# A change to a kernel

A Trainium2 kernel in raw Bass. Each change is traced through the code before it is run; then its result is given, and at the end why.

## The inputs

From the reference program:

~~~python
D_MODEL = 1024
BATCH = 1
SEQ = 128
DEPTH = 2
DEC_BATCH = 1
DEC_SEQ = 1024
PAST_LEN = 128
GRID_W = 64
N_MIXERS = 2
N_HYENA = (DEPTH + 1) // 2
N_SSD = DEPTH // 2
RMS_EPS = 1e-6
HY_SHORT_W = 3
HY_EMB = 33
HY_BANDS = (HY_EMB - 1) // 2
HY_HIDDEN = 64
HY_SHORT_DECAY_FRAC = 0.3
HY_LONG_DECAY_FRAC = 1.5
HY_DECAY_TARGET = 1e-2
HY_MAX_DECAY = math.log(HY_DECAY_TARGET) / HY_SHORT_DECAY_FRAC
HY_MIN_DECAY = math.log(HY_DECAY_TARGET) / HY_LONG_DECAY_FRAC
SSD_D_INNER = 2 * D_MODEL
SSD_HEAD_DIM = 64
SSD_HEADS = SSD_D_INNER // SSD_HEAD_DIM
SSD_GROUPS = 4
SSD_STATE = 128
SSD_CONV_W = 5
SSD_CHUNK = 128
SSD_XBC = SSD_D_INNER + 2 * SSD_GROUPS * SSD_STATE
SSD_IN = SSD_D_INNER + SSD_XBC + 2 * SSD_HEADS
N_EXPERTS = 16
EXPERT_FF = 1024
EC_FACTOR = 2
kernel_name = 'hybrid_hyena_ssd_expert_choice_dit_step'
~~~

The reference program's inputs, by name, type and shape:

~~~text
x_prompt: float32 [1, 128, 1024]
x_sample: float32 [1, 1024, 1024]
state_ssd: float32 [1, 1, 2, 32, 64, 128]
c: float32 [1, 1024]
c_ctx: float32 [1024]
norm_g: float32 [2, 2, 1024]
ada_w: float32 [2, 1024, 6144]
ada_b: float32 [2, 6144]
hy_in_w: float32 [1, 1024, 3072]
hy_in_b: float32 [1, 3072]
hy_short_w: float32 [1, 3, 3072]
hy_short_b: float32 [1, 3072]
hy_f_w1: float32 [1, 33, 64]
hy_f_b1: float32 [1, 64]
hy_f_w2: float32 [1, 64, 64]
hy_f_b2: float32 [1, 64]
hy_f_w3: float32 [1, 64, 2048]
hy_f_freq: float32 [1, 64]
hy_f_bias: float32 [1, 1024]
hy_out_w: float32 [1, 1024, 1024]
ssd_in_w: float32 [1, 1024, 5184]
ssd_conv_w: float32 [1, 5, 3072]
ssd_conv_b: float32 [1, 3072]
ssd_dt_bias: float32 [1, 2, 32]
ssd_A_log: float32 [1, 2, 32]
ssd_D: float32 [1, 32]
ssd_norm_g: float32 [1, 2048]
ssd_out_w: float32 [1, 2048, 1024]
moe_router: float32 [2, 1024, 16]
moe_w_gate: float32 [2, 16, 1024, 1024]
moe_w_up: float32 [2, 16, 1024, 1024]
moe_w_down: float32 [2, 16, 1024, 1024]
final_norm_g: float32 [1024]
~~~

## The kernel

This version passes the check below. Parts that the changes do not touch are left out, as marked.

~~~python
from contextlib import ExitStack
import numpy as np
import concourse.bass as bass
from concourse import mybir
F32 = mybir.dt.float32
F32R = mybir.dt.float32r
U32 = mybir.dt.uint32
ALU = mybir.AluOpType
ACT = mybir.ActivationFunctionType
AX = mybir.AxisListType
P = 128
D = 1024
KD = D // P
TILES = 9
# ... lines 15 to 75 left out
COND_PAD = 32
class Modulation:
    def __init__(self, io, keep, ring, rows, s_in, s_acc):
        self.keep, self.ring, self.rows, self.s_in, self.s_acc = keep, ring, rows, s_in, s_acc
        self.ada = io["ada_w"].rearrange("l (u k p) n -> p l u k n", p=P, u=ADA_SLOTS)
    def load_ahead(self, sp, n):
        at, half = n * HALF, ADA_SLOTS // 2
        for v in range(2):
            us = slice(v * half, (v + 1) * half)
            sp.dma_start(self.ahead[:, n - 1, us, :, :], self.ada[:, 0, us, :, at:at + HALF]).then_inc(self.s_ahead[n - 1][v], 16)
    def load(self, sp, n):
        layer, at = n // 12, n % 12 * HALF
        for u in range(ADA_SLOTS):
            if n:
                sp.wait_ge(self.s_acc, (ADA_SLOTS * (n - 1) if n > FRONT_PIECES else 0) + u + 1)
            sp.dma_start(self.ring[:, u, :, :], self.ada[:, layer, u, :, at:at + HALF]).then_inc(self.s_in[u], 16)
    def product(self, pe, n, out):
        ahead = 1 <= n < FRONT_PIECES
        ring = self.ahead[:, n - 1, :, :, :] if ahead else self.ring
        for u in range(ADA_SLOTS):
            if not ahead:
                pe.wait_ge(self.s_in[u], 16 * (n - FRONT_PIECES + 2 if n else 1))
            elif u % 2 == 0:
                pe.wait_ge(self.s_ahead[n - 1][u // 2], 16)
            for k in range(ADA_K):
                for j in range(4):
                    ins = pe.matmul(out[32 * j:32 * j + 32, :], self.keep["cond_t"][:, u * ADA_K + k, :],
                                    ring[:, u, k, j * P:(j + 1) * P],
                                    start=(u == 0 and k == 0), stop=(u == ADA_SLOTS - 1 and k == ADA_K - 1))
            ins.then_inc(self.s_acc, 1)
    def finished(self, eng, n):
        eng.wait_ge(self.s_acc, ADA_SLOTS * (n + 1))
def row_blocks(a):
    return a.rearrange("(n j w) -> j n w", j=4, w=P)
def phase_front(nc, io, keep):
    mod = keep["modulation"]
    rows = mod.rows
    with ExitStack() as ctx:
        m = Mem(nc, ctx, "front_")
        RING = 3
        cond_rows = m.sb("cond_rows", [16, P])
        cond_t = keep["cond_t"]
        stage = m.sb("stage", [P, 4, P])
        filt = keep["filter_net"]
        filt.weights(m)
        HF = 3
        w, split = keep["hy_w"], keep["hy_split"]
        s_wh, s_wl = keep["s_hy_lead"], keep["s_hy_rest"]
        d_all = m.sb("d_all", [P, 1, HEADS])
        s_d = m.sem("d_in")
        work = keep["hyena_work"][:, :].rearrange("p (n d) -> p n d", d=D)
        xr, pos, xn, junk = work[:, 0:RING, :], work[:, 3:5, :], work[:, 5:7, :], work[:, 7, :]
        hf = m.sb("h", [P, HF, KD, P])
        st = m.sb("stats", [P, 2, 3])
        pb = keep["first_banks"]
        s_c = m.sem("cond_in")
        s_stage = m.sem("stage_in")
        s_rows0 = m.sem("rows_zero")
        s_bias = m.sem("bias_in")
        s_pad = m.sem("cond_padding_zero")
        s_ct = m.sem("cond_transposed")
        s_silu = m.sem("cond_ready")
        s_row = m.sem("piece_in_rows")
        s_dve = m.sem("dve")
        s_tr = m.sem("param_transposed")
        s_mt = m.sem("rows_transposed")
        s_done = m.sem("params_kept")
        s_gain = m.sem("gain_ready")
        s_x = [m.sem(f"x_in{b}") for b in range(RING)]
        s_pos = [m.sem(f"pos_in{b}") for b in range(2)]
        s_add = m.sem("x_added")
        s_sq = m.sem("squared")
        s_rt = m.sem("root")
        s_rc = m.sem("reciprocal")
        s_xn = m.sem("scaled")
        s_xt = m.sem("x_transposed")
        s_ea = m.sem("evicted_act")
        s_ed = m.sem("evicted_dve")
        s_hi = m.sem("leading_ready")
        s_lo = m.sem("trailing_ready")
        h_hi, h_lo = keep["h_parts"]
        PIECE_BANK = (3, 4, 3, 4)
        WEIGHTS_BEHIND = (2, 3)
        ACT_K = 5
        FIRST, SECOND = range(0, KD // 2), range(KD // 2, KD)
        THIRDS_BEHIND = {5: ((0, 0, FIRST),), 6: ((0, 0, SECOND),), 7: ((1, 0, FIRST),),
                         8: ((1, 0, SECOND), (0, 1, range(KD)), (1, 1, range(KD)))}
# ... lines 163 to 170 stand in the diff
            return keep["gain1"][:, 0, c, k:k + 1], keep["shift1"][:, 0, c, k:k + 1]
        with nc.Block() as block:
            @block.sync
            def _(sp):
                sp.dma_start(cond_rows[0:8, :], io["c_ctx"].rearrange("(k p) -> k p", p=P)).then_inc(s_c, 16)
                sp.dma_start(cond_rows[8:16, :], io["c"][0].rearrange("(k p) -> k p", p=P)).then_inc(s_c, 16)
                filt.load(sp)
                mod.load(sp, 0)
                for n in range(1, FRONT_PIECES):
                    mod.load_ahead(sp, n)
                for t in range(TILES):
                    b = t % RING
                    if t >= RING:
                        sp.wait_ge(s_xn, t - RING + 1)
                    sp.dma_start(xr[:, b, :], src(t)).then_inc(s_x[b], 16)
                    if t:
                        if t >= 3:
                            sp.wait_ge(s_add, t - 2)
                        sp.dma_start(pos[:, t % 2, :], io["pos"][(t - 1) * P:t * P, :]).then_inc(s_pos[t % 2], 16)
                    if t in WEIGHTS_BEHIND:
                        hyena_weights(sp, io, keep, t - WEIGHTS_BEHIND[0])
                hyena_weights(sp, io, keep, 2)
                mod.load(sp, FRONT_PIECES)
            @block.gpsimd
            def _(pool):
                for n, name in enumerate(("hy_f_b1", "hy_f_b2", "hy_f_freq")):
                    for half in range(2):
                        pool.dma_start(stage[F_ROW + n:F_ROW + n + 1, 3, half * HY_HID:(half + 1) * HY_HID], io[name]
                                       ).then_inc(s_stage, 16)
                for n, (source, at, cnt) in enumerate(keep["param_rows"]):
                    pool.dma_start(stage[at[1]:at[1] + cnt, at[0], :], source).then_inc(s_stage, 16)
                pool.dma_start(d_all[:, :], io["ssd_D"].partition_broadcast(P)).then_inc(s_d, 16)
            @block.scalar
            def _(act):
                def tile_stats(t):
                    b = t % 2
                    if t == 0:
                        act.wait_ge(s_x[0], 16)
                    else:
                        act.wait_ge(s_add, t)
                        act.wait_ge(s_sq, t)
                    if t >= 2:
                        act.wait_ge(s_rc, t - 1)
                    act.activation(junk, xr[:, t % RING, :], ACT.Square, accum_out=st[:, b, 0:1]).then_inc(s_sq, 1)
                    act.wait_ge(s_sq, t + 1)
                    act.activation(st[:, b, 1:2], st[:, b, 0:1], ACT.Sqrt, bias=keep["eps"][:, 0:1], scale=1.0 / D
                                   ).then_inc(s_rt, 1)
                def tile_evict(t):
                    act.wait_ge(s_xt, t + 1)
                    if t == 0:
                        act.wait_ge(s_gain, 4)
                    if t >= HF:
# ... lines 223 to 229 stand in the diff
                        act.wait_ge(filt.s_mm, 2)
                    act.wait_ge(s_ea, ACT_K * (t + 1))
                    act.wait_ge(s_ed, (KD - ACT_K) * (t + 1))
                    act.activation(h_hi[:, :, t * P:(t + 1) * P], hf[:, t % HF, :, :], ACT.Copy).then_inc(s_hi, 1)
                act.wait_ge(s_ct, 1)
                act.wait_ge(s_pad, 2)
                for c in range(2):
                    act.activation(cond_t[:, :, c], pb[:, 0, 8 * c:8 * c + 8], ACT.Silu).then_inc(s_silu, 1)
                act.wait_ge(s_rows0, 1)
                for layer in range(2):
                    for c in range(2):
                        act.dma_start(rows[c::32, layer * 12:layer * 12 + 12, :], row_blocks(io["ada_b"][layer])
                                      ).then_inc(s_bias, 16)
                filt.sine(act, 0)
                tile_stats(0)
                for t in range(TILES + 2):
                    if t + 1 < TILES:
                        tile_stats(t + 1)
                    if 1 <= t <= TILES:
                        tile_evict(t - 1)
                    if t >= 2:
                        tile_lead(t - 2)
                    if t in WEIGHTS_BEHIND:
                        q = t - WEIGHTS_BEHIND[0]
                        act.wait_ge(keep["s_hy_w"][q], 16)
                        act.activation(split[:, q, 0, :, :], w[:, q, :, :], ACT.Copy).then_inc(s_wh, 1)
            @block.tensor
            def _(pe):
# ... lines 258 to 263 stand in the diff
                pe.wait_ge(keep["s_const"], 16)
                pe.wait_ge(s_c, 32)
                pe.transpose(pb[:, 0, 0:16], cond_rows[:, :], keep["ident"][0:16, 0:16]).then_inc(s_ct, 1)
                pe.wait_ge(s_silu, 2)
                mod.product(pe, 0, pb[:, PIECE_BANK[0], 0:P])
                pe.wait_ge(s_stage, 16 * (len(keep["param_rows"]) + 6))
                for n, cnt in enumerate(keep["param_counts"]):
                    pe.transpose(pb[:, PARAM_BANK, n * P:n * P + cnt], stage[0:cnt, n, :],
                                 keep["ident"][0:cnt, 0:cnt]).then_inc(s_tr, 1)
                filt.products(pe, pb, 0)
                mod.product(pe, 1, pb[:, PIECE_BANK[1], 0:P])
                for n in range(2, FRONT_PIECES):
                    pe.wait_ge(s_row, n - 1)
                    mod.product(pe, n, pb[:, PIECE_BANK[n], 0:P])
                pe.wait_ge(s_row, FRONT_PIECES)
                for n in range(FRONT_PIECES):
                    ins = pe.transpose(pb[:, MOD_BANK, n * P:(n + 1) * P], rows[:, n, :], keep["ident"][:, :])
                ins.then_inc(s_mt, 1)
                filt.products(pe, pb, 1)
# ... lines 283 to 293 stand in the diff
                        for q, piece, ks in THIRDS_BEHIND[t]:
                            project(q, piece, ks)
            @block.vector
            def _(dve):
                ch = Chain(dve, s_dve)
                dve.memset(cond_t[:, :, :], 0.0).then_inc(s_pad, 1)
                dve.memset(rows[:, :, :], 0.0).then_inc(s_rows0, 1)
                ch.link(dve.memset(keep["eps"][:, :], EPS))
                dve.memset(st[:, :, :], 0.0).then_inc(s_pad, 1)
                def piece(n):
                    mod.finished(dve, n)
                    dve.tensor_tensor(rows[:, n, :], pb[:, PIECE_BANK[n], 0:P], rows[:, n, :], ALU.add).then_inc(s_row, 1)
                def tile_position(t):
                    b = t % RING
                    if 0 < t < TILES:
                        dve.wait_ge(s_x[b], 16 * (t // RING + 1))
                        dve.wait_ge(s_pos[t % 2], 16 * ((t + 1) // 2))
                        dve.tensor_tensor(xr[:, b, :], xr[:, b, :], pos[:, t % 2, :], ALU.add).then_inc(s_add, 1)
                def tile_scale(t):
                    b = t % 2
                    dve.wait_ge(s_rt, t + 1)
                    dve.reciprocal(st[:, b, 2:3], st[:, b, 1:2]).then_inc(s_rc, 1)
                    dve.wait_ge(s_rc, t + 1)
                    if t >= 2:
                        dve.wait_ge(s_xt, t - 1)
                    dve.tensor_scalar(xn[:, b, :], xr[:, t % RING, :], st[:, b, 2:3], None, ALU.mult).then_inc(s_xn, 1)
                def tile_evict(t):
                    dve.wait_ge(s_xt, t + 1)
                    if t >= HF:
# ... lines 323 to 329 stand in the diff
                    dve.tensor_tensor(h_lo[:, :, t * P:(t + 1) * P], hf[:, t % HF, :, :],
                                      h_hi[:, :, t * P:(t + 1) * P].bitcast(F32), ALU.subtract).then_inc(s_lo, 1)
                dve.wait_ge(s_bias, 64)
                piece(0)
                dve.wait_ge(s_tr, 4)
                for n, cnt in enumerate(keep["param_counts"]):
                    dve.tensor_copy(keep["prm"][:, n, 0:cnt], pb[:, PARAM_BANK, n * P:n * P + cnt]).then_inc(s_done, 1)
                dve.wait_ge(s_done, 4)
                filt.angles(dve, pb, 0)
                piece(1)
                piece(2)
                piece(3)
                dve.wait_ge(s_d, 16)
                for h in range(2):
                    dve.tensor_copy(keep["d_skip"][h * HEAD:(h + 1) * HEAD, :], d_all[h * HEAD:(h + 1) * HEAD, 0, h::2])
                tile_position(1)
                dve.wait_ge(s_mt, 1)
                turned = pb[:, MOD_BANK, :].rearrange("p (n j w) -> p n j w", n=FRONT_PIECES, j=4)
                for c in range(2):
                    modulation_columns(dve, keep, 0, c, slice(0, KD), turned[:, 0:2, :, c], turned[:, 2:4, :, c], s_gain)
                dve.wait_ge(s_gain, 4)
                for t in range(TILES + 3):
                    if t:
                        tile_position(t + 1)
                    if t < TILES:
                        tile_scale(t)
                    if t >= 3:
                        tile_rest(t - 3)
                    if 1 <= t <= TILES:
                        tile_evict(t - 1)
                    if t - 1 in WEIGHTS_BEHIND:
                        q = t - 1 - WEIGHTS_BEHIND[0]
                        dve.wait_ge(s_wh, q + 1)
                        dve.tensor_tensor(split[:, q, 1, :, :], w[:, q, :, :], split[:, q, 0, :, :].bitcast(F32),
                                          ALU.subtract).then_inc(s_wl, 1)
                    if t == 0:
                        filt.first_angle(dve, pb, 1)
def modulation_columns(dve, keep, layer, c, ks, shift, scale, s_gain):
    if shift is not None:
        dve.tensor_copy(keep["shift1"][:, layer, c, ks].rearrange("p (n j) -> p n j", j=4), shift).then_inc(s_gain, 1)
    if scale is not None:
        gains = keep["prm"][:, 3, layer * KD + ks.start:layer * KD + ks.stop]
        dve.scalar_tensor_tensor(keep["gain1"][:, layer, c, ks].rearrange("p (n j) -> p n j", j=4), scale, 1.0,
                                 gains.rearrange("p (n j) -> p n j", j=4), ALU.add, ALU.mult).then_inc(s_gain, 1)
def phase_norm(nc, io, keep, layer):
    x_rows = io["x_dram"].rearrange("(t p) d -> t p d", p=P)
    with ExitStack() as ctx:
        m = Mem(nc, ctx, f"norm{layer}_")
        RING = 4
        xr = m.sb("x", [P, RING, D])
        xn = m.sb("xn", [P, 2, D])
        junk = m.sb("junk", [P, D])
        HF = 3
        hf = m.sb("h", [P, HF, KD, P])
        w, split, wdt, dt_split = keep["ssd_w"], keep["ssd_split"], keep["ssd_wdt"], keep["ssd_dt_split"]
        s_wh, s_wl, s_dts = keep["s_ssd_lead"], keep["s_ssd_rest"], keep["s_ssd_dt_split"]
        LOADS_BEHIND, DT_SPLIT_AT, SPLIT_AT = RING + 1, 3, 4
        FIRST, SECOND = range(0, KD // 2), range(KD // 2, KD)
        THIRDS_BEHIND = {5: ((None, 0, FIRST),), 6: ((None, 0, SECOND),), 7: ((0, 0, FIRST),),
                         8: ((0, 0, SECOND), (None, 1, range(KD)), (0, 1, range(KD)))}
        st = m.sb("stats", [P, 2, 3])
        pb = keep["ssd_banks"]
        s_x = [m.sem(f"x_in{b}") for b in range(RING)]
        s_warm = m.sem("root_table_in")
        s_sq = m.sem("squared")
        s_rt = m.sem("root")
        s_rc = m.sem("reciprocal")
        s_xn = m.sem("scaled")
        s_tr = m.sem("transposed")
        s_ea = m.sem("evicted_act")
        s_ed = m.sem("evicted_dve")
        s_hi = m.sem("leading_ready")
        s_lo = m.sem("trailing_ready")
        h_hi, h_lo = keep["h_parts"]
        def turned(t, k):
            return pb[:, ((6, 7), (2, 5))[t % 2][k // 4], (k % 4) * P:(k % 4 + 1) * P]
        def args(t, k):
            c = CTX if t == 0 else LATENT
            return keep["gain1"][:, layer, c, k:k + 1], keep["shift1"][:, layer, c, k:k + 1]
        with nc.Block() as block:
            @block.sync
            def _(sp):
                for t in range(TILES):
                    b = t % RING
                    if t >= RING:
                        sp.wait_ge(s_xn, t - RING + 1)
                    sp.dma_start(xr[:, b, :], x_rows[t]).then_inc(s_x[b], 16)
                    if t == LOADS_BEHIND:
                        ssd_first(sp, io, keep)
            @block.scalar
            def _(act):
                def tile_stats(t):
                    b = t % 2
                    act.wait_ge(s_x[t % RING], 16 * (t // RING + 1))
                    if t:
                        act.wait_ge(s_sq, t)
                    if t >= 2:
                        act.wait_ge(s_rc, t - 1)
                    act.activation(junk[:, :], xr[:, t % RING, :], ACT.Square, accum_out=st[:, b, 0:1]).then_inc(s_sq, 1)
                    act.wait_ge(s_sq, t + 1)
                    act.activation(st[:, b, 1:2], st[:, b, 0:1], ACT.Sqrt, bias=keep["eps"][:, 0:1], scale=1.0 / D
                                   ).then_inc(s_rt, 1)
                def tile_evict(t):
                    act.wait_ge(s_tr, t + 1)
                    if t >= HF:
                        act.wait_ge(s_lo, t - HF + 1)
                    for k in range(0, 4):
                        gain, shift = args(t, k)
                        act.activation(hf[:, t % HF, k, :], turned(t, k),
                                       ACT.Identity, bias=shift, scale=gain).then_inc(s_ea, 1)
                def tile_lead(t):
                    act.wait_ge(s_ea, 4 * t + 4)
                    act.wait_ge(s_ed, 4 * t + 4)
                    act.activation(h_hi[:, :, t * P:(t + 1) * P], hf[:, t % HF, :, :], ACT.Copy).then_inc(s_hi, 1)
# ... lines 444 to 460 left out
            def _(pe):
                def project(q, piece, ks):
# ... lines 463 to 466 left out
                    pe.wait_ge(s_lo, 3 * piece + 3)
# ... lines 468 to 471 left out
                for t in range(TILES):
                    pe.wait_ge(s_xn, t + 1)
                    if t >= 2:
                        pe.wait_ge(s_ea, 4 * (t - 1))
                        pe.wait_ge(s_ed, 4 * (t - 1))
# ... lines 477 to 484 left out
            def _(dve):
# ... lines 486 to 493 left out
                def tile_evict(t):
                    dve.wait_ge(s_tr, t + 1)
                    if t >= HF:
                        dve.wait_ge(s_lo, t - HF + 1)
                    for k in range(4, KD):
                        gain, shift = args(t, k)
                        dve.tensor_scalar(hf[:, t % HF, k, :], turned(t, k),
                                          gain, shift, ALU.mult, ALU.add).then_inc(s_ed, 1)
                def tile_rest(t):
                    dve.wait_ge(s_hi, t + 1)
                    dve.tensor_tensor(h_lo[:, :, t * P:(t + 1) * P], hf[:, t % HF, :, :],
                                      h_hi[:, :, t * P:(t + 1) * P].bitcast(F32), ALU.subtract).then_inc(s_lo, 1)
                for t in range(TILES + 3):
                    if t < TILES:
                        tile_scale(t)
                    if t >= 3:
                        tile_rest(t - 3)
                    if 1 <= t <= TILES:
                        tile_evict(t - 1)
                    if t == DT_SPLIT_AT + 1:
                        dve.wait_ge(s_dts, 1)
                        dve.tensor_tensor(dt_split[:, 1, :, :], wdt[:, :, :], dt_split[:, 0, :, :].bitcast(F32), ALU.subtract
                                          ).then_inc(s_dts, 1)
                    if t == SPLIT_AT + 1:
                        dve.wait_ge(s_wh, 1)
                        dve.tensor_tensor(split[:, 0, 1, :, :], w[:, 0, :, :], split[:, 0, 0, :, :].bitcast(F32),
                                          ALU.subtract).then_inc(s_wl, 1)
# ... lines 521 to 525 left out
def phase_hyena_in(nc, io, keep):
    mod = keep["modulation"]
    rows = mod.rows
    with ExitStack() as ctx:
# ... lines 530 to 532 left out
        filt = keep["filter_net"]
# ... lines 534 to 540 left out
        s_hi, s_lo = keep["s_hy_lead"], keep["s_hy_rest"]
# ... lines 542 to 562 left out
        def bank(q):
# ... lines 564 to 568 left out
        def piece_out(q):
            return pb[:, bank(q), THIRD:HALF]
        def turned_out(q):
            return pb[:, bank(q) + 1, THIRD:HALF]
# ... lines 573 to 575 left out
        with nc.Block() as block:
            @block.sync
            def _(sp):
# ... lines 579 to 589 left out
                for q in range(HY_TILES):
                    if q + 3 < HY_TILES:
                        sp.wait_ge(s_lo, q + 1)
# ... lines 593 to 607 left out
            def _(pe):
                def project(q):
                    pe.wait_ge(s_lo, q + 1)
# ... lines 611 to 613 left out
                    product3(pe, lambda piece: pb[:, bank(q) + piece, 0:THIRD],
# ... lines 615 to 642 left out
            def _(act):
                def evict(q):
# ... lines 645 to 654 left out
                    act.activation(pad[:, pd, 1:1 + CTX_ROWS], pb[:, bank(q), 0:CTX_ROWS], ACT.Identity, bias=bias)
                    act.activation(pad[:, pd, LAT_AT + 1:THIRD + 3], pb[:, bank(q), CTX_ROWS:THIRD], ACT.Identity, bias=bias)
                    act.activation(pad[:, pd, THIRD + 3:GAPPED + 1].rearrange("p (a c) -> p a c", c=THIRD),
                                   pb[:, bank(q) + 1:bank(q) + 3, 0:THIRD], ACT.Identity, bias=bias).then_inc(s_ev, 1)
# ... lines 659 to 662 left out
                def lead(q):
                    act.wait_ge(keep["s_hy_w"][q % 3], 16 * (q // 3 + 1))
                    if q >= 2:
                        act.wait_ge(s_lo, q - 1)
                        act.wait_ge(s_mm, q - 1)
                    act.activation(split[:, q % 2, 0, :, :], w[:, q % 3, :, :], ACT.Copy).then_inc(s_hi, 1)
# ... lines 669 to 679 left out
                for q in range(HY_TILES):
# ... lines 681 to 683 left out
                    if q == 1:
                        filt.sine(act, 1)
# ... lines 686 to 691 left out
            def _(dve):
                def rest(q):
                    dve.wait_ge(s_hi, q + 1)
                    dve.tensor_tensor(split[:, q % 2, 1, :, :], w[:, q % 3, :, :],
                                      split[:, q % 2, 0, :, :].bitcast(F32), ALU.subtract).then_inc(s_lo, 1)
# ... lines 697 to 719 left out
                filt.other_angles(dve, 1)
# ... lines 721 to 761 left out
class Filter:
    PIECES = 3
    WIDTH = FOLD // PIECES
    def __init__(self, nc, m, io, filt, prm, columns, later, mod):
        self.io, self.filt, self.col = io, filt, columns
# ... lines 767 to 771 left out
        self.arg, self.turns = (arg, filt), (turns, later)
# ... lines 773 to 776 left out
        self.s_first = m.sem("angle_summed")
# ... lines 778 to 803 left out
    def sine(self, act, layer):
        act.wait_ge(self.s_arg, layer + 1)
        act.activation((self.h1, self.filt)[layer][:, :], self.arg[layer][:, :], ACT.Sin).then_inc(self.s_sin, 1)
# ... lines 807 to 809 left out
    def first_angle(self, dve, pb, layer):
# ... lines 811 to 818 left out
        dve.tensor_scalar(arg[:, :].rearrange("p (a c) -> p a c", c=self.WIDTH), pb[:, 0:self.PIECES, 0:self.WIDTH],
                          self.freq, col[:, layer:1 + layer], ALU.mult, ALU.add).then_inc(self.s_first, 1)
    def other_angles(self, dve, layer):
        ch = Chain(dve, self.s_dve, 2 + 4 * layer)
        arg, turns = self.arg[layer], self.turns[layer]
        dve.wait_ge(self.s_first, layer + 1)
        ch.link(dve.tensor_scalar(turns[:, :], arg[:, :], 1 / (2 * np.pi), ROUND, ALU.mult, ALU.add))
        ch.link(dve.tensor_scalar(turns[:, :], turns[:, :], ROUND, None, ALU.subtract))
# ... lines 827 to 862 left out
def phase_long_conv(nc, io, keep):
    with ExitStack() as ctx:
# ... lines 865 to 910 left out
        filt = keep["filt"]
# ... lines 912 to 918 left out
        with nc.Block() as block:
# ... lines 920 to 950 left out
            def _(pe):
# ... lines 952 to 988 left out
                with pe.Fori(0, 2) as h:
                    pe.wait_ge(s_half, h * 64 + 64)
                    pe.wait_ge(s_ve, h * CT_HALF)
                    for i, pair in enumerate(PAIRS):
# ... lines 993 to 997 left out
                        for back in range(2):
                            rows = slice(back * HY_HID, (back + 1) * HY_HID)
                            ins = pe.matmul(pb[:, 4 + 2 * (i % 2) + back, :], filt[rows, pair * P:(pair + 1) * P], w3[rows, :],
# ... lines 1001 to 1090 left out
            def _(dve):
                tt_ = dve.tensor_tensor
                with dve.Fori(0, 2) as h:
# ... lines 1094 to 1104 left out
                    def rest(out, src, lead, ready):
                        dve.wait_ge(s_zh, h * 18 + ready)
                        tt_(out, src, lead.bitcast(F32), ALU.subtract).then_inc(s_zl, 1)
# ... lines 1108 to 1131 left out
                    tt_(zz(1), a, b, ALU.subtract).then_inc(s_zk, 1)
                    rest_filter(0)
                    rest_filter(1)
                    tt_(zz(2), zz(4), zz(6), ALU.subtract).then_inc(s_zk, 1)
                    tt_(zz(3), zz(7), zz(5), ALU.subtract).then_inc(s_zk, 1)
                    rest_filter(2)
                    for n in range(4):
                        step(tt_(q(n), q(n), q(n + 4), ALU.subtract))
# ... lines 1140 to 1143 left out
                    step(tt_(q(5), q(3), q(1), ALU.subtract))
# ... lines 1145 to 1147 left out
                    stt(zz(5), q(4), -SQ, q(2), ALU.mult, ALU.subtract).then_inc(s_zk, 1)
# ... lines 1149 to 1165 left out
                    tt_(zz(2), x(0), x(2), ALU.subtract).then_inc(s_zu, 1)
                    tt_(x(3), x(3), x(1), ALU.subtract).then_inc(s_zu, 1)
                    tt_(zz(0), a, b, ALU.add).then_inc(s_zu, 1)
                    tt_(zz(1), a, b, ALU.subtract).then_inc(s_zu, 1)
# ... lines 1170 to 1174 left out
                    stt(zz(5), b, -SQ, x(2), ALU.mult, ALU.subtract).then_inc(s_zu, 1)
# ... lines 1176 to 1183 left out
                    for at, blk in enumerate(U_ORDER):
# ... lines 1185 to 1193 left out
                        step(tt_(yf[blk][:, RE, :], halves[0], halves[1], ALU.subtract))
# ... lines 1195 to 1204 left out
                    for ct in range(CT_HALF):
# ... lines 1206 to 1212 left out
                        step(tt_(t_(2, 2), piece(2, 2), piece(4, 2), ALU.subtract))
                        step(tt_(t_(4), piece(6), piece(7), ALU.add))
                        step(tt_(t_(5), piece(6), piece(7), ALU.subtract))
                        done()
                        step(tt_(t_(6), t_(4), piece(0), ALU.add))
                        step(tt_(t_(7), t_(4), piece(0), ALU.subtract))
# ... lines 1219 to 1222 left out
                        step(tt_(y[2], t_(7), t_(3), ALU.subtract))
                        done()
                        step(tt_(t_(6), t_(2), t_(1), ALU.subtract))
                        step(tt_(t_(7), t_(2), t_(1), ALU.add))
                        step(tt_(t_(0), t_(5), piece(1), ALU.subtract))
# ... lines 1228 to 1245 left out
class Router:
# ... lines 1247 to 1382 left out
    def shift(self, dve, ch, n):
# ... lines 1384 to 1386 left out
        dve.tensor_tensor(self.lg[:, a:b, :], self.lg[:, a:b, :], self.top[:, 0, a:b].unsqueeze(2).broadcast_to([P, b - a, EXPERTS]),
                          ALU.subtract).then_inc(self.s_sh, 1)
# ... lines 1389 to 1399 left out
def phase_hyena_out(nc, io, keep):
    x_rows = io["x_dram"].rearrange("(t p) d -> t p d", p=P)
    with ExitStack() as ctx:
# ... lines 1403 to 1419 left out
        s_hi = m.sem("leading_ready")
        s_lo = m.sem("trailing_ready")
# ... lines 1422 to 1434 left out
        with nc.Block() as block:
            @block.sync
            def _(sp):
                def load_g(t):
                    if t >= G_RING:
                        sp.wait_ge(s_lo, lead_count(t - G_RING))
# ... lines 1441 to 1467 left out
            def _(act):
                def lead(t):
                    act.wait_ge(s_g[t % G_RING], 16 * (t // G_RING + 1))
                    if t >= 2:
                        act.wait_ge(s_mm, t - 1)
                        act.wait_ge(s_lo, lead_count(t - 2))
                    act.activation(g_parts[:, t % 2, 0, :, :], g[:, t % G_RING, :, :], ACT.Copy).then_inc(s_hi, 1)
                for half in range(2):
                    act.wait_ge(s_w[half], 16)
                    for piece in range(W_PIECES):
                        ks, cols = weight_piece(half, piece)
                        act.activation(w_parts[:, 0, ks, cols], w[:, ks, cols], ACT.Copy).then_inc(s_hi, 1)
# ... lines 1480 to 1505 left out
            def _(pe):
                def project(t, half):
                    if half == 0:
                        pe.wait_ge(s_lo, lead_count(t))
                        if t >= 2:
                            pe.wait_ge(s_t, t - 1)
                    for k in range(KD):
                        if t == 0 and half and k % 2 == 0:
                            pe.wait_ge(s_lo, piece_count(1, k // 2))
# ... lines 1515 to 1536 left out
            def _(dve):
                ch = Chain(dve, router.s_dve)
                def rest_of_weights(half):
                    for piece in range(W_PIECES):
                        ks, cols = weight_piece(half, piece)
                        dve.wait_ge(s_hi, piece_count(half, piece))
                        dve.tensor_tensor(w_parts[:, 1, ks, cols], w[:, ks, cols], w_parts[:, 0, ks, cols].bitcast(F32), ALU.subtract
                                          ).then_inc(s_lo, 1)
                def rest(t):
                    dve.wait_ge(s_hi, lead_count(t))
                    dve.tensor_tensor(g_parts[:, t % 2, 1, :, :], g[:, t % G_RING, :, :],
                                      g_parts[:, t % 2, 0, :, :].bitcast(F32), ALU.subtract).then_inc(s_lo, 1)
# ... lines 1549 to 1594 left out
class Choice:
# ... lines 1596 to 1616 left out
    def choose(self, dve, ch):
# ... lines 1618 to 1633 left out
        ch.link(dve.tensor_tensor(idxf[first, :], idxf[first, :], late[:, 1, :], ALU.subtract))
# ... lines 1635 to 1674 left out
def phase_route(nc, io, keep, layer):
    x_rows = io["x_dram"].rearrange("(t p) d -> t p d", p=P)
    h_rows = io["h_dram"].rearrange("(t p) d -> t p d", p=P)
    with ExitStack() as ctx:
# ... lines 1679 to 1720 left out
        with nc.Block() as block:
# ... lines 1722 to 1836 left out
            def _(dve):
# ... lines 1838 to 1857 left out
                def shift(n):
# ... lines 1859 to 1861 left out
                    dve.tensor_tensor(lg[:, a:b, :], lg[:, a:b, :], top[:, 0, a:b].unsqueeze(2).broadcast_to([P, b - a, EXPERTS]),
                                      ALU.subtract).then_inc(s_sh, 1)
# ... lines 1864 to 1895 left out
def phase_experts(nc, io, keep, layer):
    with ExitStack() as ctx:
# ... lines 1898 to 1958 left out
        with nc.Block() as block:
# ... lines 1960 to 2147 left out
            def _(dve):
                def rest(e, half, part):
                    dve.wait_ge(s_wh, e * 4 + (2 * half + part + 1))
                    ks = slice(4 * part, 4 * part + 4)
                    dve.tensor_tensor(wd[:, half, 1, ks, :], ring[:, 4 + half, ks, :], wd[:, half, 0, ks, :].bitcast(F32),
                                      ALU.subtract).then_inc(s_wl, 1)
# ... lines 2154 to 2197 left out
                def expert(e, last):
                    for f in range(KD):
# ... lines 2200 to 2206 left out
                        dve.tensor_tensor(hid_parts[:, 1, f, :], hid[:, f % 2, :], hid_parts[:, 0, f, :].bitcast(F32),
                                          ALU.subtract).then_inc(s_hl, 1)
# ... lines 2209 to 2294 left out
def phase_ssd_in(nc, io, keep):
    with ExitStack() as ctx:
# ... lines 2297 to 2311 left out
        s_hi, s_lo, s_dts = keep["s_ssd_lead"], keep["s_ssd_rest"], keep["s_ssd_dt_split"]
# ... lines 2313 to 2342 left out
        def bank(q):
# ... lines 2344 to 2372 left out
        with nc.Block() as block:
            @block.sync
            def _(sp):
# ... lines 2376 to 2401 left out
                def load(q):
                    if q < TILES_IN:
                        sp.wait_ge(s_lo, q - SSD_RING + 1)
# ... lines 2405 to 2430 left out
            def _(pe):
                def project(q, half):
                    if half == 0:
                        pe.wait_ge(s_lo, q + 1)
                        if q >= 2:
                            pe.wait_ge(s_ev, q - 1)
                    ins = product3(pe, lambda piece: pb[:, bank(q) + piece, 0:THIRD],
# ... lines 2438 to 2553 left out
            def _(act):
                ch = Chain(act, s_act)
                def lead(q):
# ... lines 2557 to 2559 left out
                    if q >= 2:
                        act.wait_ge(s_lo, q - 1)
                        act.wait_ge(s_mm, q - 1)
                    act.activation(split[:, q % 2, 0, :, :], w[:, q % SSD_RING, :, :], ACT.Copy).then_inc(s_hi, 1)
                def z_tile(q):
                    act.wait_ge(s_mm, q + 1)
                    wait_out_free(act, q)
                    act.activation(out[:, q % 2, 0:TOK].rearrange("p (a c) -> p a c", c=THIRD),
                                   pb[:, bank(q):bank(q) + 3, 0:THIRD], ACT.Silu).then_inc(s_ev, 1)
                def xbc_tile(q):
# ... lines 2570 to 2574 left out
                    act.activation(pad[:, b, 2:2 + CTX_ROWS], pb[:, bank(q), 0:CTX_ROWS], ACT.Copy)
                    act.activation(pad[:, b, LAT_AT + 2:THIRD + 4], pb[:, bank(q), CTX_ROWS:THIRD], ACT.Copy)
                    act.activation(pad[:, b, THIRD + 4:GAPPED + 2].rearrange("p (a c) -> p a c", c=THIRD),
                                   pb[:, bank(q) + 1:bank(q) + 3, 0:THIRD], ACT.Copy).then_inc(s_ev, 1)
# ... lines 2579 to 2688 left out
            def _(dve):
                ch = Chain(dve, s_dve)
                def rest(q):
                    if q >= TILES_IN:
                        return
                    dve.wait_ge(s_hi, q + 1)
                    dve.tensor_tensor(split[:, q % 2, 1, :, :], w[:, q % SSD_RING, :, :], split[:, q % 2, 0, :, :].bitcast(F32),
                                      ALU.subtract).then_inc(s_lo, 1)
# ... lines 2697 to 2829 left out
def phase_scan(nc, io, keep):
# ... lines 2831 to 2833 left out
    with ExitStack() as ctx:
# ... lines 2835 to 2892 left out
        with nc.Block() as block:
# ... lines 2894 to 3027 left out
            def _(dve):
                def exponents(n):
# ... lines 3030 to 3033 left out
                    for h in range(GH):
                        col = HEADS + g * GH + h
                        ins = dve.tensor_scalar(cum[:, r, BWD, h, :], cum[:, r, BWD, h, :], rates[:, t, R_CUM, col:col + 1], 0.0,
                                                ALU.subtract, ALU.min)
# ... lines 3038 to 3117 left out
def build(nc, io):
    with ExitStack() as ctx:
# ... lines 3120 to 3156 left out
        keep["filt"] = early.sb("filt", [P, FOLD])
# ... lines 3158 to 3163 left out
        with ExitStack() as inner:
# ... lines 3165 to 3175 left out
            keep["filter_net"] = Filter(nc, early, io, keep["filt"], keep["prm"], columns, later, keep["modulation"])
            keep["h_parts"] = [inner.enter_context(nc.sbuf_tensor(f"h0_{part}", [P, KD, TOK], F32R))
# ... lines 3178 to 3185 left out
        with ExitStack() as ssd:
            keep["rates"] = ssd.enter_context(nc.sbuf_tensor("rates", [P, TILES, 5, 2 * HEADS], F32))
            with ExitStack() as inner:
                keep["h_parts"] = [inner.enter_context(nc.sbuf_tensor(f"h1_{part}", [P, KD, TOK], F32R))
# ... lines 3190 to 3281 left out
~~~

## The check

Each version is built for the chip and then run in the instruction-level simulator with its race detector on. The run must end, and the outputs must be finite and agree with the reference within bounds. A version can fail by a data race, a semaphore race, a deadlock, NaN or inf, wrong values, a read of memory that it has not written, or a refusal by the build. The simulator fills memory that was never written with NaN and refuses most reads of bytes that still belong to an earlier tile.

## Change 1, to the kernel above

~~~diff
--- before.py
+++ after.py
@@ -163,8 +163,8 @@
         PARAM_BANK, MOD_BANK = 7, 4
         def src(t):
             return io["x_prompt"][0] if t == 0 else io["x_sample"][0, (t - 1) * P:t * P, :]
-        def turned_x(k):
-            bank = 6 if k < 4 else 5 if k < ACT_K else 7
+        def turned_x(t, k):
+            bank = (6 if k < 4 else 5 if k < ACT_K else 7) if t % 2 == 0 else (2 if k < 4 else MOD_BANK)
             return pb[:, bank, (k % 4) * P:(k % 4 + 1) * P]
         def args(t, k):
             c = CTX if t == 0 else LATENT
@@ -223,7 +223,7 @@
                         act.wait_ge(s_lo, t - HF + 1)
                     for k in range(0, ACT_K):
                         gain, shift = args(t, k)
-                        act.activation(hf[:, t % HF, k, :], turned_x(k),
+                        act.activation(hf[:, t % HF, k, :], turned_x(t, k),
                                        ACT.Identity, bias=shift, scale=gain).then_inc(s_ea, 1)
                 def tile_lead(t):
                     if t == 0:
@@ -258,6 +258,9 @@
                 def project(q, piece, ks):
                     pe.wait_ge(s_wl, q + 1)
                     pe.wait_ge(s_lo, 3 * piece + 3)
+                    if 3 * q + piece == MOD_BANK:
+                        pe.wait_ge(s_ea, ACT_K * (TILES - 1))
+                        pe.wait_ge(s_ed, (KD - ACT_K) * (TILES - 1))
                     product3(pe, lambda piece: pb[:, 3 * q + piece, 0:THIRD],
                              (split[:, q, 0, :, :], split[:, q, 1, :, :]), lambda w_, k: w_[:, k, :],
                              keep["h_parts"], third, ks, (piece,))
@@ -283,11 +286,13 @@
                 pe.wait_ge(s_done, 4)
                 for t in range(TILES):
                     pe.wait_ge(s_xn, t + 1)
-                    if t:
-                        pe.wait_ge(s_ea, ACT_K * t)
-                        pe.wait_ge(s_ed, (KD - ACT_K) * t)
+                    if t == 1:
+                        pe.wait_ge(filt.s_first, 2)
+                    if t >= 2:
+                        pe.wait_ge(s_ea, ACT_K * (t - 1))
+                        pe.wait_ge(s_ed, (KD - ACT_K) * (t - 1))
                     for k in range(KD):
-                        ins = pe.transpose(turned_x(k),
+                        ins = pe.transpose(turned_x(t, k),
                                            xn[:, t % 2, k * P:(k + 1) * P], keep["ident"][:, :])
                     ins.then_inc(s_xt, 1)
                     if t in THIRDS_BEHIND:
@@ -323,7 +328,7 @@
                         dve.wait_ge(s_lo, t - HF + 1)
                     for k in range(ACT_K, KD):
                         gain, shift = args(t, k)
-                        dve.tensor_scalar(hf[:, t % HF, k, :], turned_x(k),
+                        dve.tensor_scalar(hf[:, t % HF, k, :], turned_x(t, k),
                                           gain, shift, ALU.mult, ALU.add).then_inc(s_ed, 1)
                 def tile_rest(t):
                     dve.wait_ge(s_hi, t + 1)
~~~

### Trace

1. The hunks in order:
   - `turned_x(t, k)`: even tiles keep banks 6 (k 0..3), 5 (k = 4) and 7 (k 5..7). Odd tiles use bank 2 (k 0..3) and `MOD_BANK` = 4 (k 4..7).
   - ScalarE `tile_evict`: reads through the new address and increments `s_ea`.
   - `project`: a new wait on `s_ea` and `s_ed` when `3 * q + piece == 4`.
   - PE tile loop: the wait for the previous tile becomes a wait for tile t-2, with a wait on `filt.s_first` at t = 1. The transposes use the new address.
   - VectorE `tile_evict`: reads through the new address and increments `s_ed`.

2. Addresses and shapes. For odd t, k = 0..3 fills columns 0..511 of bank 2 and k = 4..7 fills columns 0..511 of bank 4. Each is 512 fp32, exactly one 2 KiB bank. Every transpose stays inside one bank, and no operand changes dtype or memory. All three printed callers pass `t`. This is legal.

3. Is bank 2 free at t = 1? Its earlier user is `filt.products(pe, pb, 1)`, which PE issued before the loop. The reader is `first_angle`, which reads `pb[:, 0:self.PIECES, 0:self.WIDTH]`, banks 0..2, and ends in `.then_inc(self.s_first, 1)`. Layer 0 gives count 1; `other_angles` with its `wait_ge(self.s_first, layer + 1)` agrees with one increment per layer. Layer 1 gives 2. The new `pe.wait_ge(filt.s_first, 2)` is met only after VectorE has read bank 2.

4. Can that wait hang? VectorE calls `filt.first_angle(dve, pb, 1)` at the end of loop trip 0, after `tile_scale(0)`. It depends on the layer 1 products, which PE issues before its tile loop. Tile 1's `s_xn` = 2 comes from VectorE trip 1, later still. No cycle forms. The opening lines of `first_angle` are left out.

5. Is bank 4 free at t = 1? It holds the turned rows from `pb[:, MOD_BANK, n * P:(n + 1) * P]`. VectorE reads them in `modulation_columns`: two values of c, two instructions each, so four increments of `s_gain`. VectorE then waits `s_gain` at 4 before `tile_scale(0)`. PE's `s_xn` = 2 at t = 1 therefore follows those reads.

6. Relaxed PE waits. At t = 2 PE needs `s_ea` 5 and `s_ed` 3: tile 0 evicted, and banks 6, 5, 7 are free. At t = 3 it needs 10 and 6: tile 1 gone from banks 2 and 4. At t = 8 it needs 35 and 21, which is tile 6. Each increment sits on one in-order engine's evictions, so these totals cover the named tile. While PE writes tile t+1, the evictors read tile t from the other bank set, so PE does not share a bank with them.

7. Projections into PSUM. `THIRDS_BEHIND` gives bank 0 at t = 5 and 6, bank 3 at t = 7, and banks 3, 1 and 4 at t = 8. Only (1, 1) meets an eviction bank. Its guard asks `ACT_K * (TILES - 1)` = 40 and 3 * 8 = 24, so tile 7, the last odd one, has left bank 4. Tile 8 is even and sits in 6, 5 and 7. Banks 2 and 5 are not projected into by these entries.

8. Can the guard hang? ScalarE evicts tile 7 in trip 8, needing `s_xt` 8 and `s_lo` 5. VectorE does `tile_rest(4)` in trip 7, after ScalarE's `tile_lead(4)` in trip 6. VectorE's own trip 8 does `tile_rest(5)`, fed by `tile_lead(5)` in ScalarE's trip 7, then evicts tile 7. Tile 8's transposes were issued before the projection. The counts are reachable.

9. Do the two evictors ever share a bank? ScalarE takes `for k in range(0, ACT_K)`, k = 0..4; VectorE takes `for k in range(ACT_K, KD)`, k = 5..7. On an even tile ScalarE reads banks 6 and 5 and VectorE reads bank 7: disjoint. On odd tile 1 ScalarE reads bank 2 for k = 0..3, then bank 4 columns 0..127 for k = 4. VectorE reads bank 4 columns 128..511 for k = 5..7. Both touch all four quadrants of bank 4.

10. Does any wait separate them? Before tile 1 ScalarE waits `s_xt` at 2 and nothing on `s_ed`. VectorE waits `s_xt` at 2 and nothing on `s_ea`. For t >= 3 each adds only `s_lo` at t - 2, which concerns an earlier tile in `hf`. The wait in `tile_lead` covers both, but it comes after the reads. `s_gain` and `s_rt` do not order them either. The same pair recurs at t = 3, 5 and 7.

11. Do columns apart, or reads on both sides, make this harmless? The Trainium skill's PSUM page says that ScalarE and VectorE at one bank and quadrant collide even when both only read and at disjoint columns; the hardware does not arbitrate, and colliding reads mostly return wrong data. Four columns sets in one bank are no separation here.

12. Could timing keep them apart? ScalarE reaches k = 4 after four evictions, and VectorE needs three in all. But VectorE runs `tile_position(t + 1)`, `tile_scale` and perhaps `tile_rest` before its evictions, and ScalarE runs `tile_stats(t + 1)` first. Overlap depends on the schedule, and no semaphore excludes it. `phase_norm` makes a contrast: ScalarE takes k 0..3 and VectorE k 4..7, each in its own bank.

13. Remaining places. `hf` slots stay guarded by `s_lo`, and `xn` slots by `s_xt` at t - 1. `tile_lead` still needs both engines' full counts for its own tile. Nothing there breaks.

14. Weighing. Bank reuse across tiles and phases closes through `s_first`, `s_gain`, the t-2 counts and the (1, 1) guard; no hang or stale read follows. The one open fault is bank 4 on odd tiles, read by ScalarE at k = 4 and by VectorE at k = 5..7 with no order between them, first at tile 1. The forecast is a PSUM bank conflict. The doubt is whether the detector reports a pair of reads.

Verdict before the run: it fails with a data race (chance of passing: 27 in 100).

### Result

The version failed with a data race.

~~~text
PsumBankConflict: PSUM bank conflict (core 0): Activation READ(hyin_early_banks) and the earlier DVE READ(hyin_early_banks) both use PSUM bank 4, partitions 0-31, and nothing orders them: the earlier instruction is DVE instruction #42 and engine Activation is only synchronized with DVE instructions through #37.
Prior Instruction I-755 : DVE TensorScalarPtr out=[dt.float32@front_h_set+1920:[[3072, 128], [1, 128]]] in=[dt.float32@hyin_early_banks_set+2432:[[4096, 128], [1, 128]], dt.float32@gain1_set+15:[[32, 128], [1, 1]], dt.float32@shift1_set+15:[[32, 128], [1, 1]]] op0=AluOpType.mult reverse0=False op1=AluOpType.add reverse1=False apply_transpose=False is_tensor_scalar_addr=False is_scalar_tensor_tensor=False is_tensor_tensor_scan=False negate_second_output=False  update:S[front_evicted_dve]++1
Current Instruction I-187 : ACT Activation out=[dt.float32@front_h_set+1536:[[3072, 128], [1, 128]]] in=[dt.float32@hyin_early_banks_set+2048:[[4096, 128], [1, 128]], dt.float32@shift1_set+12:[[32, 128], [1, 1]], dt.float32@gain1_set+12:[[32, 128], [1, 1]], 0] func=ActivationFunctionType.Identity  update:S[front_evicted_act]++1
~~~

## Trying a fix

Step 9 found this, and step 10 the missing order. I-755 is VectorE at tile 1, k = 7 (input 2432 = 2048 + 384); I-187 is ScalarE at k = 4 (input 2048), both bank 4. Odd k = 4 needs its own bank: bank 1, with a guard before projection (0, 1).

~~~diff
--- before.py
+++ after.py
@@ -165,5 +165,5 @@
             return io["x_prompt"][0] if t == 0 else io["x_sample"][0, (t - 1) * P:t * P, :]
         def turned_x(t, k):
-            bank = (6 if k < 4 else 5 if k < ACT_K else 7) if t % 2 == 0 else (2 if k < 4 else MOD_BANK)
+            bank = (6 if k < 4 else 5 if k < ACT_K else 7) if t % 2 == 0 else (2 if k < 4 else 1 if k < ACT_K else MOD_BANK)
             return pb[:, bank, (k % 4) * P:(k % 4 + 1) * P]
         def args(t, k):
@@ -259,5 +259,5 @@
                     pe.wait_ge(s_wl, q + 1)
                     pe.wait_ge(s_lo, 3 * piece + 3)
-                    if 3 * q + piece == MOD_BANK:
+                    if 3 * q + piece in (1, MOD_BANK):
                         pe.wait_ge(s_ea, ACT_K * (TILES - 1))
                         pe.wait_ge(s_ed, (KD - ACT_K) * (TILES - 1))
~~~

On odd tiles ScalarE now reads banks 2 and 1, VectorE bank 4 alone. Bank 1 is free at tile 1 through `s_first` at 2, since `first_angle` reads banks 0 to 2. Its next user, projection (0, 1) at t = 8, waits for counts 40 and 24, which tile 7's evictions reach without that projection. The remaining risk is a hidden conflict in left-out code, and it looks small. Chance of passing: 90 in 100.

The patched version passed the check.

The passing run confirms that bank 1 gives k = 4 of odd tiles a bank apart from VectorE's; the patched version was not run on a chip. The patch cures the fault and keeps the alternation of banks. It adds an order: projection (0, 1) now waits for tile 7's evictions, and for bank 1 alone `s_ea` at 40 would do. No run tested the new guard alone.

## Why change 1 failed

The rule that decides the case is that ScalarE and VectorE may not touch one PSUM bank and quadrant with no wait between them, two reads included. It comes from the message and the Trainium skill's PSUM page, which agree.

In the kernel before the change, `5 if k < ACT_K else 7` gave k = 4 a bank of its own.

A chip is exposed too (not run): the PSUM page measured ScalarE-read with VectorE-read on one bank and quadrant raising an error and mostly wrong data, disjoint columns included, when the reads overlap.

The trace in hindsight. Steps 9 to 11 decided it: the k split, the missing wait between the engines, and reads at disjoint columns still colliding. The counts recompute: 35 and 21 before tile 8, 40 and 24 at the guard, `s_lo` 5 for tile 7. The result settles the doubt of step 14: the detector does report a pair of reads. The message shows the VectorE read first, which step 12 left to the schedule. The same counts, 40 and 24, guard bank 1 in the patched version. Step 4 rests partly on left-out lines of `Filter`, as it says, and step 3 on them too; the conflict does not depend on them.

To carry over. When a change re-maps PSUM banks for data that ScalarE and VectorE evict in parallel, list the banks and quadrants each engine touches for every parity, and require that no bank and quadrant appears in both lists unless a wait orders the two, reads included.
